# A change to a kernel

A Trainium2 kernel in raw Bass. Each change is traced through the code before it is run; then its result is given, and at the end why.

## The inputs

From the reference program:

~~~python
D_MODEL = 1024
BATCH = 1
SEQ = 512
DEPTH = 1
ATTN_HEADS = 8
HEAD_DIM = 64
ATTN_WIDTH = ATTN_HEADS * HEAD_DIM
MOBA_BLOCK = 256
MOBA_TOPK = 3
MOBA_QCHUNK = 128
REL_BUCKETS = 32
REL_MAX_DISTANCE = 2048
GMLP_WIDTH = D_MODEL // 2
GMLP_GROUPS = 8
GMLP_GROUP_DIM = GMLP_WIDTH // GMLP_GROUPS
GMLP_CHUNK = 128
PEER_HEADS = 8
PEER_NKEYS = 128
PEER_EXPERTS = PEER_NKEYS * PEER_NKEYS
PEER_QDIM = 128
PEER_HALF = PEER_QDIM // 2
PEER_TOPK = 16
PEER_TOKCHUNK = 128
IN_WIDTH = 3 * ATTN_WIDTH + 2 * GMLP_WIDTH + 2 * D_MODEL
NORM_EPS = 1e-6
NEG_INF = -1e30
kernel_name = "hybrid_moba_gmlp_peer_block"
_drawn_inputs = setup_inputs
def setup_inputs(seed: int = 0) -> dict:
    key = jax.random.key(seed)
    ks = jax.random.split(key, 24)
    f32 = jnp.float32
    L = DEPTH
    def nrm(k, shape, scale):
        return jax.random.normal(k, shape, f32) * scale
    return {
        "x": nrm(ks[0], (BATCH, SEQ, D_MODEL), 1.0),
        "c": nrm(ks[1], (BATCH, D_MODEL), 1.0),
        "ada_w": nrm(ks[2], (L, D_MODEL, 6 * D_MODEL), 0.5 * D_MODEL ** -0.5),
        "ada_b": nrm(ks[3], (L, 6 * D_MODEL), 0.02),
        "pre_g1": 1.0 + nrm(ks[4], (L, D_MODEL), 0.02),
        "post_g1": 1.0 + nrm(ks[5], (L, D_MODEL), 0.02),
        "w_in": nrm(ks[6], (L, D_MODEL, IN_WIDTH), D_MODEL ** -0.5),
        "gmlp_ln_g": 1.0 + nrm(ks[7], (L, GMLP_WIDTH), 0.02),
        "gmlp_ln_b": nrm(ks[8], (L, GMLP_WIDTH), 0.02),
        "gmlp_w_s": nrm(ks[9], (L, GMLP_GROUPS, GMLP_CHUNK, GMLP_CHUNK), GMLP_CHUNK ** -0.5),
        "gmlp_b_s": 1.0 + nrm(ks[10], (L, GMLP_GROUPS, GMLP_CHUNK), 0.02),
        "rel_bias": nrm(ks[11], (REL_BUCKETS, ATTN_HEADS), 0.5),
        "w_branch_attn": nrm(ks[12], (L, ATTN_WIDTH, D_MODEL), ATTN_WIDTH ** -0.5),
        "w_branch_gmlp": nrm(ks[13], (L, GMLP_WIDTH, D_MODEL), GMLP_WIDTH ** -0.5),
        "w_out": nrm(ks[14], (L, D_MODEL, D_MODEL), D_MODEL ** -0.5),
        "pre_g2": 1.0 + nrm(ks[15], (L, D_MODEL), 0.02),
        "post_g2": 1.0 + nrm(ks[16], (L, D_MODEL), 0.02),
        "peer_w_query": nrm(ks[17], (L, D_MODEL, PEER_HEADS * PEER_QDIM), D_MODEL ** -0.5),
        "peer_sub_keys": nrm(ks[18], (L, 2, PEER_NKEYS, PEER_HALF), PEER_HALF ** -0.5),
        "peer_u": nrm(ks[19], (L, PEER_EXPERTS, D_MODEL), D_MODEL ** -0.5),
        "peer_v": nrm(ks[20], (L, PEER_EXPERTS, D_MODEL), D_MODEL ** -0.5),
    }
def setup_inputs(seed=0):
    import zlib
    import numpy as np
    out = dict(_drawn_inputs(seed))
    spreads = {}
    factors = {'gmlp_ln_g': 3.466, 'gmlp_ln_b': 3.648, 'gmlp_b_s': 2.87, 'post_g2': 8.0}
    for name, (base, spread) in spreads.items():
        noise = np.random.default_rng([zlib.crc32(name.encode()), seed]).standard_normal(out[name].shape)
        drawn = base * np.exp(spread * noise) if base else spread * noise
        out[name] = jnp.asarray(drawn.astype(out[name].dtype))
    for name, factor in factors.items():
        out[name] = (out[name] * factor).astype(out[name].dtype)
    return out
~~~

## The kernel

This version passes the check below. Parts that the changes do not touch are left out, as marked.

~~~python
from contextlib import ExitStack
import math
import numpy as np
import concourse.bass as bass
from concourse import mybir
P = 128
D = 1024
S = 512
NT = S // P
KD = D // P
HALF = 512
H, DH = 8, 64
# ... lines 13 to 57 left out
DT = NT - 1
EX = P // 2
DS = DT * P - EX
# ... lines 61 to 64 left out
BEGUN = 2
# ... lines 66 to 71 left out
def begun_early(n, c):
    return isinstance(n, int) and n == 0 and c < BEGUN
def split(n, c):
    return computed(n, c) - BEGUN
# ... lines 76 to 152 left out
def build(nc, x, c, ada_w, ada_b, rows_g, w_in, ln_gb, w_s, b_s, rel, w_branch, w_out, w_query, keys,
  u_exp, u_by_key, v_exp, hot, ident_in, anti_in, out):
    bias_dram = nc.dram_tensor("bias_scratch", [H, 2 * S], F32, kind="Internal").ap()
    ctx = ExitStack()
    with ctx:
        def sb(name, shape, dt=F32):
            return ctx.enter_context(nc.sbuf_tensor(name, shape, dt))
        def sem(name):
            return ctx.enter_context(nc.semaphore(name))
# ... lines 162 to 236 left out
        h2_hi = at("h2_hi", split_at, [P, KD, DS], F32R)
        h2_lo = at("h2_lo", split_at + 10, [P, KD, DS], F32R)
        picksT = at("picksT", 178.5, [P, 3, DS])
# ... lines 240 to 254 left out
        w_row = at("w_row", 131.5, [P, STEP, DS])
# ... lines 256 to 259 left out
        gel = at("gel", 169.5, [P, 2, DS])
        gated = at("gated", 172.5, [P, 2, DS])
        g_both = at("g_both", 177, [P, 2, DS, 2], F32R)
# ... lines 263 to 266 left out
        a_out = [at(f"a_out{s}", 28 + 1.25 * s, [P, DS]) for s in range(3)]
        a_early = at("a_early", 32.5, [P, DS])
        h2T_kept = at("h2T_kept", 0, [P, KD, DS])
        gel_begun = [at(f"gel_begun{c}", 12 + 1.25 * c, [P, DS]) for c in range(BEGUN)]
# ... lines 271 to 279 left out
        def y_bank(t, f):
            return (banks[2 * t + f] if t < DT - 1 else banks[6 + f])[:, :]
# ... lines 282 to 302 left out
        banks = [ctx.enter_context(nc.psum_tensor(f"bank{i}", [P, HALF], F32)) for i in range(8)]
        bank_full = [sem(f"bank_full{i}") for i in range(8)]
        bank_free = [sem(f"bank_free{i}") for i in range(8)]
        def bank(*job):
            return banks[PLACES[job][0]]
# ... lines 308 to 344 left out
        w_full, w_staged, picks_copied = sem("w_full"), sem("w_staged"), sem("picks_copied")
# ... lines 346 to 352 left out
        u_hi_done, u_lo_done, v_hi_done, v_lo_done, a_full, gel_done, gated_done, g_hi_done, g_lo_done, v_done = (
            sem(n) for n in ("u_hi_done", "u_lo_done", "v_hi_done", "v_lo_done", "a_full", "gel_done",
# ... lines 355 to 370 left out
        ALL_GROUPS = DS // 4
# ... lines 372 to 382 left out
        a_dram = nc.dram_tensor("a_scratch", [N_RUN, P, DS], F32, kind="Internal").ap()
# ... lines 384 to 409 left out
        def _(sp):
# ... lines 411 to 481 left out
            def load_gates(q, b):
                sp.dma_start(w_row[:, q, 0:DS - EX].rearrange("p (t n) -> p t n", t=SPLIT), w_rows[b]).then_inc(w_row_in[q], 16)
# ... lines 484 to 499 left out
            sp.dma_start(h2T_kept, h2T[:, :, 0:DS]).then_inc(x_saved, 16)
# ... lines 501 to 549 left out
        def _(pool):
# ... lines 551 to 637 left out
            pool.wait_ge(a_full, BEGUN)
            gather_v(0, 0)
            pool.wait_ge(gated_done, BEGUN)
# ... lines 641 to 662 left out
        def _(pe):
# ... lines 664 to 866 left out
            def spread(g, place, ones, gates):
# ... lines 868 to 872 left out
                for j in range(4):
                    last = pe.matmul(banks[6 + place % 2][:, j * P:(j + 1) * P], ones[:, j], gates[:, j],
                                     start=True, stop=True)
                last.then_inc(w_full, 1)
            def first_ahead(k, part):
                o = banks[4 + k % 2][:, 0:DS]
# ... lines 879 to 882 left out
                for d in (2 * part, 2 * part + 1):
                    last = pe.matmul(o, u_early[k % 4][:, d], h2T[:, d, 0:DS], start=(d == 0), stop=(d == KD - 1))
# ... lines 885 to 902 left out
            def first_begun(c, part):
                o = banks[4 + c][:, 0:DS]
# ... lines 905 to 910 left out
                if part == 3:
                    last.then_inc(a_full, 1)
# ... lines 913 to 927 left out
            def first(n, c):
# ... lines 929 to 932 left out
                if not isinstance(j, int) or j >= 2:
                    pe.wait_ge(gel_done, j - 1)
                o = banks[6 + r][:, 0:DS]
# ... lines 936 to 939 left out
                last.then_inc(a_full, 1)
            def second(n, c):
# ... lines 942 to 945 left out
                both = g_both[:, r, DS - EX:DS].rearrange("p t a -> p (t a)")
                for f in range(2):
                    o, half = banks[2 * (DT - 1) + f][:, :], slice(f * HALF, (f + 1) * HALF)
# ... lines 949 to 952 left out
                for t in range(DT - 1):
                    hi, lo = (g_both[:, r, t * P:(t + 1) * P, a] for a in range(2))
                    for f in range(2):
                        o, half = banks[2 * t + f][:, :], slice(f * HALF, (f + 1) * HALF)
# ... lines 957 to 965 left out
            first(0, BEGUN)
            for c in range(RUN):
                if c >= BEGUN:
# ... lines 969 to 979 left out
            pe.wait_ge(gel_done, NK)
            pe.wait_ge(v_rows_used[1], N_STEP)
            for f in range(2):
                half = slice(f * HALF, (f + 1) * HALF)
                pe.matmul(banks[6 + f][EX:P, :], fold[:, 1], acc_x[:, half], start=True, stop=True)
                pe.wait_ge(parts_copied, f + 1)
                pe.matmul(banks[6 + f][0:EX, :], fold[:, 0], y_parts[:, half], start=True, stop=True).then_inc(folded, 1)
        @block.scalar
        def _(act):
# ... lines 989 to 1020 left out
            def out_of_banks(b):
                for j in range(4):
# ... lines 1023 to 1028 left out
                    else:
                        act.activation((zu, zv)[b - 3][:, j, :], o[:, :], ACT.Gelu_apprx_tanh).then_inc(done, 1)
# ... lines 1031 to 1157 left out
            def picks_across(t):
                o = take(act, "kT", t)
                n = min(P, DS - t * P)
# ... lines 1161 to 1179 left out
            h2_across(2)
            x_squares(3)
            query(2, 0)
            def stage(g, r, t, at_token):
                act.wait_ge(w_full, g + 1)
                o = banks[6 + r][:, :].rearrange("p (t b) -> p b t", t=4)
                tokens = slice(at_token, at_token + 4) if isinstance(at_token, int) else bass.ds(at_token, 4)
                act.activation(staged[t][:, :, tokens], o, ACT.Copy).then_inc(w_staged, 1)
            def late_hots(m, t):
                n = m + (EARLY - EARLY // 4 + t * DS_GROUPS // 4 + 1)
                for j in range(4):
                    ins = act.activation(late_apart[:, j], lane, ACT.Abs,
                                         bias=picksT[:, 0, bass.ds(m * 16 + (t * P + 12 + j), 1)], scale=-1.0)
                ins.then_inc(apart_done, 1)
                act.wait_ge(apart_done, n)
                act.activation(hot1[3], late_apart, ACT.Relu, bias=one, scale=-1.0).then_inc(hot1_act, 1)
            def stages(t, lo, hi):
                with act.Fori(lo, hi) as m:
                    for r in range(4):
                        stage(m * 4 + (t * DS_GROUPS + r), r % 2, t, m * 16 + 4 * r)
                        if r == 0:
                            late_hots(m, t)
            def first_hots(g):
                r = g % 2
                if g >= 2:
                    act.wait_ge(w_full, g - 1)
                if g >= 1:
                    act.wait_ge(hot1_act, g)
                for j in range(4):
                    at_t = slice(4 * g + j, 4 * g + j + 1)
                    ins = act.activation(apart[:, j], lane, ACT.Abs, bias=picksT[:, 0, at_t], scale=-1.0)
                ins.then_inc(apart_done, 1)
                act.wait_ge(apart_done, g + 1)
                act.activation(first_hot1[r], apart, ACT.Relu, bias=one, scale=-1.0).then_inc(hot1_act, 1)
            act.wait_ge(h2_ready, NT)
            act.wait_ge(sq_ready, sq[0])
            multiplied(act, *group("y"))
            act.wait_ge(pool_const, 2)
            stored(act, ("kT", 0))
            first_hots(0)
            first_hots(1)
            query(2, 1)
            h2_across(3)
            for g in range(EARLY):
                stage(g, g % 2, 0, 4 * g)
                if g in AHEAD_OUT:
                    k = AHEAD_OUT[g]
                    act.wait_ge(a_early_full, k + 1)
                    if k >= 3:
                        act.wait_ge(a_saved, 16 * (k - 2))
                    act.activation(a_out[k % 3], banks[4 + k % 2][:, 0:DS], ACT.Copy).then_inc(a_copied, 1)
                if g + 2 < EARLY:
                    first_hots(g + 2)
                step, t, n = WITH_GROUP[g] if g < len(WITH_GROUP) else (None, 0, 0)
                if step == "query" and n in (3, 7):
                    query(t, n // 4)
                elif step == "match":
                    match_keys(t)
                if g == 14:
                    gates_exp(1)
                if g == 26:
                    gates_exp(2)
            act.wait_ge(h2x_in, 32)
            act.activation(h2_hi, h2T[:, :, 0:DS], ACT.Copy).then_inc(h2_hi_done, 1)
            gates_exp(3)
            picks_across(1)
            picks_across(2)
            act.wait_ge(a_saved, 16 * N_RUN)
            stages(0, EARLY // 4, DS_GROUPS // 4)
            act.wait_ge(h2_lo_done, 1)
            act.wait_ge(x_saved, 16 * (NT + 1))
            act.wait_ge(ex_in, 64)
            multiplied(act, ("kT", 1), *group("pq"))
            stages(1, 0, DS_GROUPS // 4)
            act.wait_ge(w_stored[0], 16)
            def u_high(n, c):
                if is_ahead(c):
                    return
                j, q, r = n * RUN + c, c % STEP, c % 2
                act.wait_ge(u_raw_in[q], 16 * u_turn(n, c))
# ... lines 1260 to 1268 stand in the diff
                act.wait_ge(v_raw_in[q], 16 * turn(n, c))
                if not isinstance(j, int) or j >= 2:
                    act.wait_ge(v_done, j - 1)
                act.activation(v_hi[:, r], v_raw[:, q], ACT.Copy).then_inc(v_hi_done, 1)
            def half_gates(n, c):
                j, q = n * RUN + c, c % STEP
                at_j = slice(j, j + 1) if isinstance(j, int) else bass.ds(j, 1)
                act.activation(w_row[:, q, DS - EX:DS], staged[SPLIT][:, at_j].rearrange("p o t -> p (o t)"), ACT.Copy)
            def block_step(n, c):
                b, r = n * RUN + c, c % 2
                if not begun_early(n, c):
                    if is_ahead(c):
                        act.wait_ge(a_early_in, n * 16 + 16)
                    else:
                        act.wait_ge(a_full, computed(n, c + 1))
                    if not isinstance(b, int) or b >= 2:
                        act.wait_ge(gated_done, b - 1)
                    act.activation(gel[:, r], a_early if is_ahead(c) else banks[6 + r][:, 0:DS], ACT.Gelu_apprx_tanh)\
                        .then_inc(gel_done, 1)
                if not isinstance(b, int) or 0 < b and b + 2 < NK:
                    u_high(n, c + 2)
                act.wait_ge(gated_done, b + 1)
                if not isinstance(b, int) or b >= 2:
                    act.wait_ge(v_done, b - 1)
                act.activation(g_both[:, r, :, 0], gated[:, r], ACT.Copy).then_inc(g_hi_done, 1)
                if not isinstance(b, int) or b + 1 < NK:
                    half_gates(n, c + 1)
                    v_high(n, c + 1)
# ... lines 1297 to 1308 stand in the diff
                    if c % STEP == 1:
                        own_gelu(n * (RUN // STEP) + c // STEP)
            run(0)
            with act.Fori(1, N_RUN - 1) as n:
                run(n)
            run(N_RUN - 1)
            act.wait_ge(v_rows_used[1], N_STEP)
            act.wait_ge(sq_ready, sq[0])
            act.activation(junk3, acc0, ACT.Square, accum_out=y_sq[:, 2 * DT:2 * DT + 1]).then_inc(y_squared, 1)
            act.wait_ge(y_full, 1)
            for f in range(2):
                act.activation(y_parts[:, f * HALF:(f + 1) * HALF], banks[2 * (DT - 1) + f][:, :], ACT.Copy)\
                    .then_inc(parts_copied, 1)
            for t in range(DT):
                if t < DT - 1:
                    act.wait_ge(y_full, t + 2)
                for f in range(2):
                    if t == DT - 1:
                        act.wait_ge(folded, f + 1)
                    act.wait_ge(y_squared, 2 * t + f + 1)
                    act.activation(junk3[:, 0:HALF], y_bank(t, f), ACT.Square,
                                   accum_out=y_sq[:, 2 * t + f:2 * t + f + 1]).then_inc(y_squared, 1)
        @block.vector
        def _(dve):
            chain = [0]
            def link(ins):
                chain[0] += 1
                ins.then_inc(dve_chain, 1)
                dve.wait_ge(dve_chain, chain[0])
            dve.wait_ge(cond_exp, 1)
            link(dve.tensor_scalar(scol, ecol, 1.0, None, ALU.add))
            link(dve.reciprocal(scol, scol))
            link(dve.tensor_tensor(scol, scol, ccol, ALU.mult))
            dve.memset(ones, 1.0).then_inc(cond_ready, 1)
            o = take(dve, "colT")
            dve.tensor_copy(ada_b_col[:, 0:KD], o[:, 0:KD])
            dve.tensor_scalar(ada_b_col[:, KD:2 * KD], o[:, KD:2 * KD], 1.0, None, ALU.add)
            dve.tensor_copy(gain1_col, o[:, 2 * KD:3 * KD]).then_inc(free("colT"), 1)
            stored(dve, ("colT",))
            def plus_bias(b):
                o = take(dve, "ada", b)
                half = mod(b // 2)[:, (b % 2) * HALF:(b % 2 + 1) * HALF]
                dve.tensor_tensor(half, o[:, :], half, ALU.add).then_inc(free("ada", b), 1)
            def with_gain(row):
                n, one, by = {2: (0, 0.0, ALU.add), 4: (1, 1.0, ALU.add), 5: (2, math.sqrt(D), ALU.mult)}[row]
                stored(dve, ("ada", 2 * row), ("ada", 2 * row + 1))
                dve.wait_ge(gains_in, 16)
                dve.scalar_tensor_tensor(mod(row), mod(row), one, gains[:, n], by, ALU.mult).then_inc(mods_ready, 1)
            def chunks(b):
                n = ADA_ORDER.index(b)
                s = sums[:, n % 2]
                if n >= 2:
                    a = ADA_ORDER[n - 2]
                    multiplied(dve, ("col", a) if a < ADA_COLS else ("ada", a))
                w = ada_landed(dve, b, 0)
                ins = dve.tensor_scalar(s, w[:, 0, :], scol[:, 0:1], None, ALU.mult)
                for k in range(1, KD):
                    link(ins)
                    if k == 4:
                        ada_landed(dve, b, 1)
                    ins = dve.scalar_tensor_tensor(s, w[:, k, :], scol[:, k:k + 1], s, ALU.mult, ALU.add)
                ins.then_inc(chunks_summed, 1)
            def column(b):
                o = take(dve, "col", b)
                at_b = slice(4 * (b % 2), 4 * (b % 2) + 4)
                if b < 2:
                    link(dve.tensor_tensor(shift_col[:, at_b], o[:, 0:4], ada_b_col[:, 0:KD][:, at_b], ALU.add))
                else:
                    link(dve.tensor_tensor(scale_col[:, at_b], o[:, 0:4], ada_b_col[:, KD:2 * KD][:, at_b], ALU.add))
                    link(dve.tensor_tensor(scale_col[:, at_b], scale_col[:, at_b], gain1_col[:, at_b], ALU.mult))
                dve.nop().then_inc(free("col", b), 1)
            def rows_scaled(q):
                for k in (2 * q, 2 * q + 1):
                    ins = dve.tensor_scalar(xnT[:, k], xnT[:, k], scale_col[:, k:k + 1], shift_col[:, k:k + 1],
                                            ALU.mult, ALU.add)
                ins.then_inc(h_scaled, 1)
            def rows_low(q):
                dve.wait_ge(h_hi_done, q + 1)
                dve.wait_ge(h_scaled, q + 1)
                two = slice(2 * q, 2 * q + 2)
# ... lines 1389 to 1644 left out
                settled()
            def divide(t):
                dve.wait_ge(expd_ready, t + 1)
                heads = expd[t].rearrange("p (h k) -> p h k", h=PH)
                tick(dve.tensor_reduce(esum, heads, AX, ALU.add))
                settled()
                tick(dve.reciprocal(einv, esum))
                settled()
                dve.tensor_tensor(picks[t][:, 2, :].rearrange("p (h k) -> p h k", h=PH), heads,
                                  einv.unsqueeze(2).to_broadcast([P, PH, TOPK]), ALU.mult).then_inc(picks_ready, 1)
            x_step(0)
            h2_step(0)
            x_step(1)
            h2_step(1)
            multiplied(dve, *group("mT"))
            dve.wait_ge(h2_ready, 2)
            pick(0)
            x_step(2)
            divide(0)
            multiplied(dve, *[("h2T", t, f) for t in range(2) for f in range(2)])
            pick(1)
            pick(2)
            divide(1)
            pick(3)
            divide(2)
            tick(dve.scalar_tensor_tensor(starts.bitcast(U32), picks[SPLIT][:, 0, :], float(NK), picks[SPLIT][:, 1, :],
                                          ALU.mult, ALU.add))
            settled()
            dve.nop().then_inc(ex_ready, 1)
            dve.wait_ge(h2_hi_done, 1)
            dve.tensor_tensor(h2_lo, h2T[:, :, 0:DS], h2_hi.bitcast(F32), ALU.subtract).then_inc(h2_lo_done, 1)
            by_four = [picks[OWN][:, a].rearrange("p (n s) -> p n s", s=GRP) for a in range(3)]
            mine = (slice(0, 3, 2), slice(0, 2)), (slice(4, 6), slice(2, 4))
            for to, of in mine:
                ins = dve.scalar_tensor_tensor(idx_by[:, :, to], by_four[0][:, :, of], float(NK), by_four[1][:, :, of],
                                               ALU.mult, ALU.add)
            tick(ins)
            settled()
            dve.wait_ge(ex_in, 64)
            by_two = [ex_picks[:, a].rearrange("p (n s) -> p n s", s=XGRP) for a in range(2)]
            dve.tensor_copy(idx_by[:, :, 1:4:2], by_two[0].bitcast(U32)).then_inc(idx_ready, 1)
            stored(dve, ("kT", 1), ("kT", 2))
            dve.wait_ge(pool_const, 2)
            def u_low(n, c):
                if is_ahead(c):
                    return
                q, r = c % STEP, c % 2
                dve.wait_ge(u_hi_done, split(n, c + 1))
                dve.tensor_tensor(u_lo[:, r], u_raw[:, q], u_hi[:, r].bitcast(F32), ALU.subtract)\
                    .then_inc(u_lo_done, 1)
            def four_groups(m):
                for r in range(4):
                    dve.wait_ge(w_full, m * 4 + (r - 3))
                    if r < 3:
                        dve.tensor_tensor(hot1[r], lane.unsqueeze(1).to_broadcast([P, 4, P]),
                                          picksT[:, 0, bass.ds(m * 16 + 4 * r, 4)].unsqueeze(2).to_broadcast([P, 4, P]),
                                          ALU.is_equal)
                    for j in range(4 - POOL_ROWS[r]):
                        token = bass.ds(m * 16 + (4 * r + j), 1)
                        ins = dve.tensor_scalar(hot2[r][:, j], lane, picksT[:, 1, token], picksT[:, 2, token],
                                                ALU.is_equal, ALU.mult)
                    ins.then_inc(hots_dve, 1)
            with dve.Fori(EARLY // 4, ALL_GROUPS // 4 - 1) as m:
                four_groups(m)
            u_low(0, BEGUN)
            with dve.Fori(ALL_GROUPS // 4 - 1, ALL_GROUPS // 4) as m:
                four_groups(m)
            divide(3)
            dve.wait_ge(a_saved, 16 * N_RUN)
            dve.wait_ge(hot1_act, EARLY + (ALL_GROUPS - EARLY) // 4)
            link(dve.memset(acc0, 0.0))
            dve.wait_ge(picks_ready, NT)
            for to, of in mine:
                ins = dve.tensor_copy(gate_by[:, :, to], by_four[2][:, :, of])
            ins.then_inc(ex_placed, 1)
            dve.tensor_copy(gate_by[:, :, 1:4:2], by_two[1]).then_inc(ex_placed, 1)
            def v_low(n, c):
                j, q, r = n * RUN + c, c % STEP, c % 2
                dve.wait_ge(v_hi_done, j + 1)
                dve.tensor_tensor(v_lo[:, r], v_raw[:, q], v_hi[:, r].bitcast(F32), ALU.subtract)\
                    .then_inc(v_lo_done, 1)
            def block_step(n, c):
                b, q, r = n * RUN + c, c % STEP, c % 2
                dve.wait_ge(gel_done, b + 1)
                dve.wait_ge(w_row_in[q], 16 * turn(n, c))
                dve.tensor_tensor(gated[:, r], gel_begun[c] if begun_early(n, c) else gel[:, r], w_row[:, q], ALU.mult)\
                    .then_inc(gated_done, 1)
                if not isinstance(b, int) or 0 < b and b + 2 < NK:
                    u_low(n, c + 2)
                dve.wait_ge(g_hi_done, b + 1)
                dve.tensor_tensor(g_both[:, r, :, 1], gated[:, r], g_both[:, r, :, 0].bitcast(F32), ALU.subtract)\
                    .then_inc(g_lo_done, 1)
            def next_values(n, c):
                b = n * RUN + c
                if not isinstance(b, int) or b + 1 < NK:
                    v_low(n, c + 1)
            def own(n, q):
                part = q % 2
                slots = range(part * PART, (part + 1) * PART)
                rows_in = 16 * PART
                if q < 2:
                    dve.wait_ge(u_rows_in[part], n * rows_in + rows_in)
                    for s in slots:
                        ins = dve.scalar_tensor_tensor(u_rows[s], u_rows[s], 1.0, h2x if s in EXTRA else h2_own,
                                                       ALU.mult, ALU.mult, accum_out=dots[:, s:s + 1])
                    ins.then_inc(u_rows_used[part], 1)
                    return
                after_first = not isinstance(n, int) or n > 0
                if q == 2:
                    dve.wait_ge(own_gelu_done, n + 1)
                    if after_first:
                        dve.wait_ge(v_rows_used[1], n)
                    at_n = slice(n, n + 1) if isinstance(n, int) else bass.ds(n, 1)
                    dve.tensor_tensor(coef, dots_gelu, gate_by[:, at_n].rearrange("p o s -> p (o s)"), ALU.mult)\
                        .then_inc(coef_tick, 1)
                    dve.wait_ge(coef_tick, n + 1)
                dve.wait_ge(v_rows_in[part], n * rows_in + rows_in)
                for s in slots:
                    into = acc_x if s in EXTRA else acc0
                    if s == 1 and after_first:
                        dve.wait_ge(acc_tick, n * 4 - 1)
                    elif s == 1:
                        dve.wait_ge(ex_placed, 3)
                    elif s == 2:
                        dve.wait_ge(acc_tick, n * 4 + 1)
                    elif s == 3:
                        dve.wait_ge(acc_tick, n * 4 + 2)
                    elif s == 4:
                        dve.wait_ge(v_rows_used[0], n + 1)
                    elif s == 5:
                        dve.wait_ge(acc_tick, n * 4 + 4)
                    ins = dve.scalar_tensor_tensor(into, v_rows[s], coef[:, s:s + 1], into, ALU.mult, ALU.add)
                    ins.then_inc(v_rows_used[part] if s % PART == PART - 1 else acc_tick, 1)
            v_low(0, 0)
            dve.wait_ge(h2x_in, 32)
            dve.wait_ge(ex_placed, 2)
            dve.wait_ge(w_full, ALL_GROUPS)
            dve.memset(acc_x, 0.0).then_inc(ex_placed, 1)
            def blocks(n, some):
                for c in some:
                    block_step(n, c)
                    own(n * (RUN // STEP) + c // STEP, c % STEP)
                    next_values(n, c)
            blocks(0, range(STEP))
            two = ident.rearrange("p (t a) -> p t a", a=2)
            dve.tensor_tensor(fold[:, 0], two[:, :, 0], two[:, :, 1], ALU.add)
            dve.tensor_tensor(fold[:, 1], ident[:, 0:EX], ident[:, EX:P], ALU.add).then_inc(fold_ready, 1)
            blocks(0, range(STEP, RUN))
            with dve.Fori(1, N_RUN - 1) as n:
                blocks(n, range(RUN))
            blocks(N_RUN - 1, range(RUN))
            dve.wait_ge(v_rows_used[1], N_STEP)
            dve.wait_ge(y_normed, 1)
            dve.wait_ge(x_returned, 16 * NT)
            r = y_rstd[:, DT:DT + 1]
            link(dve.scalar_tensor_tensor(acc0, acc0, r, gate2, ALU.mult, ALU.mult))
            dve.tensor_tensor(acc0, x_back[:, OWN, :], acc0, ALU.add).then_inc(out_ready, 1)
            for t in range(DT):
                r = y_rstd[:, t:t + 1]
                dve.wait_ge(y_normed, t + 2)
                for f in range(2):
                    half = slice(f * HALF, (f + 1) * HALF)
                    link(dve.scalar_tensor_tensor(y_out[:, t, half], y_bank(t, f), r, gate2[:, half],
                                                  ALU.mult, ALU.mult))
                    dve.tensor_tensor(y_out[:, t, half], x_back[:, t, half], y_out[:, t, half], ALU.add)\
                        .then_inc(out_ready, 1)
def kernel(x, c, ada_w, ada_b, pre_g1, post_g1, w_in, gmlp_ln_g, gmlp_ln_b, gmlp_w_s, gmlp_b_s, rel_bias,
# ... lines 1812 to 1837 left out
~~~

## The check

Each version is built for the chip and then run in the instruction-level simulator with its race detector on. The run must end, and the outputs must be finite and agree with the reference within bounds. A version can fail by a data race, a semaphore race, a deadlock, NaN or inf, wrong values, a read of memory that it has not written, or a refusal by the build. The simulator fills memory that was never written with NaN and refuses most reads of bytes that still belong to an earlier tile.

## Change 1, to the kernel above

~~~diff
--- before.py
+++ after.py
@@ -1260,9 +1260,14 @@
                 if not isinstance(j, int) or j > BEGUN:
                     act.wait_ge(a_full, computed(n, c - 1))
                 act.activation(u_hi[:, r], u_raw[:, q], ACT.Copy).then_inc(u_hi_done, 1)
-            stages(2, 0, 3)
+            def gelu_begun(c):
+                act.wait_ge(a_full, c + 1)
+                act.activation(gel_begun[c], banks[4 + c][:, 0:DS], ACT.Gelu_apprx_tanh).then_inc(gel_done, 1)
+            stages(2, 0, 2)
             act.wait_ge(w_upper_stored, 16)
             u_high(0, BEGUN)
+            stages(2, 2, 3)
+            gelu_begun(0)
             stages(2, 3, (ALL_GROUPS - 2 * DS_GROUPS) // 4)
             def v_high(n, c):
                 j, q, r = n * RUN + c, c % STEP, c % 2
@@ -1297,12 +1302,11 @@
             def own_gelu(n):
                 act.wait_ge(u_rows_used[1], n + 1)
                 act.activation(dots_gelu, dots, ACT.Gelu_apprx_tanh).then_inc(own_gelu_done, 1)
-            for c in range(BEGUN):
-                act.wait_ge(a_full, c + 1)
-                act.activation(gel_begun[c], banks[4 + c][:, 0:DS], ACT.Gelu_apprx_tanh).then_inc(gel_done, 1)
+            v_high(0, 0)
             act.wait_ge(w_staged, ALL_GROUPS)
             half_gates(0, 0)
-            v_high(0, 0)
+            for c in range(1, BEGUN):
+                gelu_begun(c)
             def run(n):
                 for c in range(RUN):
                     block_step(n, c)
~~~

### Trace

1. The hunks in order.
   - `stages(2, 0, 3)` becomes `stages(2, 0, 2)`, then `u_high(0, BEGUN)`, then `stages(2, 2, 3)`. This moves one `u_hi[:, 0]` write, `u_hi_done`, and the wait on `w_upper_stored`.
   - `gelu_begun(c)` is defined, and `gelu_begun(0)` goes before the last `stages`. It reads bank 4, writes `gel_begun[0]`, waits on `a_full`, and increments `gel_done`.
   - The old loop over both begun blocks is removed. `v_high(0, 0)` moves ahead of the `w_staged` wait and `half_gates(0, 0)`. `gelu_begun(1)` follows these.

2. Sizes: DS = 3·128 − 64 = 320 and ALL_GROUPS = 80. A 128-token tile holds 32 groups of four tokens, so `stages(2, 0, 2)` covers groups 64..71, `stages(2, 2, 3)` covers 72..75, and the last call covers 76..79. No group is skipped or repeated.

3. Does `u_high(0, 2)` gain a bad wait? Its j is 2, and `j > BEGUN` is false, so it has no `a_full` wait. It needs `u_raw_in` and `w_upper_stored`, whose producers are left out. DVE's `u_low(0, BEGUN)` still follows the loop up to m = 18, so DVE gets its operand no later in the ACT queue. The count `u_hi_done` = 1 is the same. No cycle is visible in these lines.

4. Can `gelu_begun(0)` deadlock? It waits for `a_full` ≥ 1, which `first_begun(0, 3)` gives. Stages 76..79 now stand behind it. A cycle would need that part to sit behind a late `spread` that waits for stage 76. The calls of `first_begun` are left out, so this stays unproved.

5. Which bytes does the early gelu touch? `gel_begun[0]` runs from 12 to 13.25 KiB, above `h2T_kept` (8·320·4 = 10,240 bytes, 0 to 10 KiB) and below `a_out` at 28. Other tenants of 12 KiB are left out. Bank 4 is read after its own `a_full`. ACT's earlier `act.wait_ge(a_saved, 16 * N_RUN)` follows the ahead copies out of banks 4 and 5. The operands are legal: ScalarE reads fp32 PSUM and writes SBUF.

6. Does `v_high(0, 0)` before the `w_staged` wait lose protection? All ACT stages have been issued and each passed `act.wait_ge(w_full, g + 1)`, up to 80, so the spreads have completed. `half_gates` reads `staged[SPLIT]` and still has `act.wait_ge(w_staged, ALL_GROUPS)` directly before it. `v_low` still waits `v_hi_done` ≥ 1. The address of `v_hi` is left out. The reader of `staged` keeps its wait, so the reordering closes there.

7. Now the counts of `gel_done`. Block 0 gives 1 and block 1 gives 2, as before. DVE waits b + 1: block 0 needs 1 and reads `gel_begun[0]`, block 1 needs 2. Both name the right write.

8. PE also waits on that semaphore. `first(0, BEGUN)` has j = 2, so `pe.wait_ge(gel_done, j - 1)` asks for 1, then `o = banks[6 + r][:, 0:DS]`. With r the block parity, that is bank 6. What does value 1 prove about bank 6? Group 78 was spread into `banks[6 + place % 2]`, bank 6, and `stage(78, 0, ...)` reads all of bank 6.

9. Before the change, `gelu_begun(0)` stood behind stages 78 and 79 on ACT. The Trainium skill's TensorE page states that ScalarE's queue is strict FIFO. `gel_done` = 1 could only arrive once ACT had gone past the bank 6 read. After the change, it arrives before stages 76..79 are issued. It is already met when PE reaches `first(0, 2)`.

10. Does another edge order PE's write after stage 78? PE's last spread is group 79 into bank 7. Reuse of bank 7 needs stage 77, i.e. `w_staged` ≥ 78; stage 78 makes it 79. Bank reuse alone therefore never covers the last bank 6 read. `u_lo_done` for block 2 comes from `u_high(0, 2)`, issued before stage 72, so it cannot cover it either. The hidden lines of `first`, or those before its first call, could hold a `w_staged` wait; no printed line does.

11. Consequence on the printed lines: PE writes columns 0..319 of bank 6 while ACT may still read it for group 78. The skill's PSUM page says such a pair in one bank and quadrant raises `PSUM_COLLISION`. Block 3 goes to bank 7 and needs `gel_done` ≥ 2, from `gelu_begun(1)`, which stands after `act.wait_ge(w_staged, ALL_GROUPS)`. That block closes.

12. Later trips: for j = 4, PE needs `gel_done` ≥ 3, block 2's gelu, which reads bank 6 itself. The middle and last runs keep their meaning; only j = 2 leaned on the moved instruction.

13. Ranking: the unordered bank 6 pair, stage 78's read against `first(0, 2)`'s write, is met first on the printed lines. A deadlock through the hidden place of `first_begun(0, 3)` is possible but unshown. A hidden `w_staged` wait on PE would turn this into a pass. The forecast is a data race.

Verdict before the run: it fails with a data race (chance of passing: 40 in 100).

### Result

The version failed with a data race.

~~~text
RaceCondition: Single-core race (core 0)
READ(w_row_147) without proper synchronization with prior op WRITE(w_row_147) which is Activation instruction #546, but this READ is only synchronized with Activation instructions through #545.
Prior Instruction I-7153 : ACT Activation wait:S[w_staged]>=80 out=[dt.float32@w_row_147_set+256:[[1280, 128], [1, 64]]] in=[dt.float32@staged2_144_set:[[8192, 128], [1, 64]], 0, 1, 0] func=ActivationFunctionType.Copy 
Current Instruction I-9867 : DVE TensorTensor wait:S[w_row_in0]>=16 out=[dt.float32@gated_153_set:[[640, 128], [1, 320]]] in=[dt.float32@gel_begun0_177_set:[[320, 128], [1, 320]], dt.float32@w_row_147_set:[[1280, 128], [1, 320]]] op=AluOpType.mult  update:S[gated_done]++1
~~~

## Trying a fix

The prior write is ACT #546, `half_gates(0, 0)`, into `w_row` columns 256..319. The current read is DVE's `gated` product in `block_step(0, 0)`, over all 320. Its `w_row_in0` wait covers only the DMA part, and `gel_done` >= 1 now comes before the last stages. What used to cover #546 was `v_low(0, 0)`: it waits `v_hi_done` >= 1, whose copy followed `half_gates(0, 0)`. The change moved `v_high(0, 0)` ahead, so that count reaches only #545. The copy can again follow the gates; this needs no new semaphore. The early `gel_done` also takes bank 6's printed protection from `first(0, BEGUN)`, as steps 8 to 10 found. PE needs `w_staged` >= `ALL_GROUPS` there; left-out lines may already supply it.

~~~diff
--- before.py
+++ after.py
@@ -964,4 +964,5 @@
             pe.wait_ge(w_staged, ALL_GROUPS)
             pe.wait_ge(h2_lo_done, 1)
+            pe.wait_ge(w_staged, ALL_GROUPS)
             first(0, BEGUN)
             for c in range(RUN):
@@ -1303,7 +1304,7 @@
                 act.wait_ge(u_rows_used[1], n + 1)
                 act.activation(dots_gelu, dots, ACT.Gelu_apprx_tanh).then_inc(own_gelu_done, 1)
-            v_high(0, 0)
             act.wait_ge(w_staged, ALL_GROUPS)
             half_gates(0, 0)
+            v_high(0, 0)
             for c in range(1, BEGUN):
                 gelu_begun(c)
~~~

DVE's `v_hi_done` wait again covers `half_gates(0, 0)`, and PE waits for stages 76 to 79 before bank 6 is written. The new PE wait adds no cycle: the original `gel_done` >= 1 already stood behind those stages. `gelu_begun(1)` still precedes ACT's `g_hi_done` for block 0, so `second(0, 0)` cannot overtake its bank 5 read. The remaining risk is a left-out user of `gel_done` or a tenant near 12 KiB. Chance of passing: 86 in 100.

The patched version passed the check.

The run confirms that restoring the gates-first order removes the reported race; it was not run on a chip. The patch cures it and gives up only the early `v_high(0, 0)`; the early gelu and `u_high` stay. The added PE wait changes nothing: the context of the patch prints the same `pe.wait_ge(w_staged, ALL_GROUPS)` two lines above it. The early `gel_done` therefore never left bank 6 unprotected, and the order of the gates and the copy is the whole cure. "PE needs `w_staged` >= `ALL_GROUPS`" is too strong: 79 already covers stage 78, bank 6's last stage read. Later blocks already put `half_gates` before `v_high`.

## Why change 1 failed

The deciding rule comes from the message: a read must be synchronized with the writer's engine at least through the writing instruction. A wait on a later compute instruction of that engine also covers the write. `half_gates` increments nothing, so it depends on such a later increment; before the change the copy in `v_high(0, 0)` gave it. `gel_done` never did, since both begun gelus stood ahead of the gates. The Trainium skill's overview calls unsynced concurrent access a real hazard, so a chip could read stale gates.

The trace in hindsight. The forecast reached the outcome by a wrong cause. Steps 8 to 11 decided it with bank 6, while the message names `w_row`.

Step 6 is where the fault was missed: "the reordering closes there" tested only the read of `staged`, not the write of `w_row`. Step 13 is not borne out in "is met first": the reported pair is another one. It is also false that a hidden `w_staged` wait on PE would turn this into a pass: that wait was there, and the version failed. Step 7 checked only `gel_begun` for the DVE instruction, not its second input.

The bank 6 doubt rested on left-out lines of `first` and those before its call. The context of the patch now prints one of them, `pe.wait_ge(w_staged, ALL_GROUPS)`, before `first(0, BEGUN)`. It orders PE's write to bank 6 after stage 78's read, so step 11's race does not exist, and step 12 is false in "only j = 2 leaned on the moved instruction". Step 4's deadlock doubt, also on left-out calls, did not appear in the passing run.

To carry over. When an instruction that increments a semaphore is moved ahead of an unsignalled read or write on the same engine, list every access on other engines that must come after it and check which wait covered that order; here `v_hi_done` guarded `w_row` although its name speaks only of `v_hi`.
